# A change to a kernel

A Trainium2 kernel in raw Bass. Each change is traced through the code before it is run; then its result is given, and at the end why.

## The inputs

From the reference program:

~~~python
D_MODEL = 1024
BATCH = 1
SEQ = 1024
DEPTH = 1
DEC_BATCH = 1
DEC_SEQ = 32
PAST_LEN = 512
CHUNK = 64
N_META = 16
Q_BLOCK = 128
META_PAD = Q_BLOCK - N_META
RET_HEADS = 4
RET_QK_DIM = D_MODEL // 8
RET_V_DIM = D_MODEL // 4
RET_QK_W = RET_HEADS * RET_QK_DIM
RET_V_W = RET_HEADS * RET_V_DIM
FOX_HEADS = 8
FOX_DIM = D_MODEL // 8
FOX_W = FOX_HEADS * FOX_DIM
D_FF = 4 * D_MODEL
ROPE_BASE = 10000.0
EPS = 1e-6
NEG_INF = -1e30
IN_SIZES = (RET_QK_W, RET_QK_W, RET_V_W, RET_V_W, FOX_W, FOX_W, FOX_W, FOX_HEADS, D_MODEL, D_MODEL)
IN_W = 2 * RET_QK_W + 2 * RET_V_W + 3 * FOX_W + FOX_HEADS + 2 * D_MODEL
kernel_name = "hybrid_retention_fox_stream_step"
_drawn_inputs = setup_inputs
def setup_inputs(seed: int = 0) -> dict:
    key = jax.random.key(seed)
    ks = jax.random.split(key, 20)
    nrm = jax.random.normal
    x_prompt = nrm(ks[0], (BATCH, SEQ, D_MODEL), jnp.float32)
    x_sample = nrm(ks[1], (DEC_BATCH, DEC_SEQ, D_MODEL), jnp.float32)
    state_ret = 0.3 * nrm(ks[2], (DEPTH, DEC_BATCH, RET_HEADS, RET_QK_DIM, RET_V_DIM), jnp.float32)
    cache_fox_k = nrm(ks[3], (DEPTH, DEC_BATCH, PAST_LEN, FOX_HEADS, FOX_DIM), jnp.float32)
    cache_fox_v = nrm(ks[4], (DEPTH, DEC_BATCH, PAST_LEN, FOX_HEADS, FOX_DIM), jnp.float32)
    b_forget = jnp.linspace(1.0, 5.0, FOX_HEADS, dtype=jnp.float32)[None, :] + 0.1 * nrm(ks[5], (DEPTH, FOX_HEADS), jnp.float32)
    cache_fox_logf = jax.nn.log_sigmoid(
        b_forget[:, None, None, :] + 0.5 * nrm(ks[6], (DEPTH, DEC_BATCH, PAST_LEN, FOX_HEADS), jnp.float32))
    meta_tokens = nrm(ks[7], (N_META, D_MODEL), jnp.float32)
    norm1_g = 1.0 + 0.02 * nrm(ks[8], (DEPTH, D_MODEL), jnp.float32)
    w_in = nrm(ks[9], (DEPTH, D_MODEL, IN_W), jnp.float32) * D_MODEL ** -0.5
    q_norm_g = 1.0 + 0.02 * nrm(ks[10], (DEPTH, FOX_DIM), jnp.float32)
    k_norm_g = 1.0 + 0.02 * nrm(ks[11], (DEPTH, FOX_DIM), jnp.float32)
    ret_gn_g = 1.0 + 0.02 * nrm(ks[12], (DEPTH, RET_V_W), jnp.float32)
    w_ret_out = nrm(ks[13], (DEPTH, RET_V_W, D_MODEL), jnp.float32) * RET_V_W ** -0.5
    w_fox_out = nrm(ks[14], (DEPTH, FOX_W, D_MODEL), jnp.float32) * FOX_W ** -0.5
    w_o = nrm(ks[15], (DEPTH, D_MODEL, D_MODEL), jnp.float32) * D_MODEL ** -0.5
    norm2_g = 1.0 + 0.02 * nrm(ks[16], (DEPTH, D_MODEL), jnp.float32)
    w_ff1 = nrm(ks[17], (DEPTH, D_MODEL, D_FF), jnp.float32) * D_MODEL ** -0.5
    w_ff2 = nrm(ks[18], (DEPTH, D_FF, D_MODEL), jnp.float32) * D_FF ** -0.5
    return {"x_prompt": x_prompt, "x_sample": x_sample, "state_ret": state_ret,
            "cache_fox_k": cache_fox_k, "cache_fox_v": cache_fox_v, "cache_fox_logf": cache_fox_logf,
            "meta_tokens": meta_tokens, "norm1_g": norm1_g, "w_in": w_in, "b_forget": b_forget,
            "q_norm_g": q_norm_g, "k_norm_g": k_norm_g, "ret_gn_g": ret_gn_g,
            "w_ret_out": w_ret_out, "w_fox_out": w_fox_out, "w_o": w_o, "norm2_g": norm2_g,
            "w_ff1": w_ff1, "w_ff2": w_ff2}
def setup_inputs(seed=0):
    import zlib
    import numpy as np
    out = dict(_drawn_inputs(seed))
    spreads = {}
    factors = {'q_norm_g': 186.898, 'ret_gn_g': 22.17, 'norm2_g': 9.279}
    for name, (base, spread) in spreads.items():
        noise = np.random.default_rng([zlib.crc32(name.encode()), seed]).standard_normal(out[name].shape)
        drawn = base * np.exp(spread * noise) if base else spread * noise
        out[name] = __import__('jax').numpy.asarray(drawn.astype(out[name].dtype))
    for name, factor in factors.items():
        out[name] = (out[name] * factor).astype(out[name].dtype)
    return out
~~~

## The kernel

This version passes the check below. Parts that the changes do not touch are left out, as marked.

~~~python
from contextlib import ExitStack
import concourse.bass as bass
from concourse import mybir
F32 = mybir.dt.float32
F32R = mybir.dt.float32r
ALU = mybir.AluOpType
ACT = mybir.ActivationFunctionType
AX = mybir.AxisListType
P = 128
D = 1024
KC = D // P
SEQ = 1024
NT = SEQ // P
NS = 32
NM = 16
NPAST = 512
NC = NPAST // P
TOUT = SEQ + NS
TALL = TOUT + NM
TPAD = (NT + 1) * P
NQ = NT + 1
FH = 8
RH = 4
RV = 256
EPS = 1e-6
SCALE = float(P) ** -0.5
NEG = -1e30
W_RQ, W_RV, W_RG, W_FQ, W_FK, W_FV, W_FF, W_GA, W_GB = 0, 1024, 2048, 3072, 4096, 5120, 6144, 6152, 7176
UNIT = 1024
NB = 2
def hybrid_step(nc, x_prompt, x_sample, state_ret, cache_k, cache_v, cache_logf, meta, norm1_g, w_in,
# ... lines 32 to 35 left out
    def sb(name, shape, dt=F32, stack=ctx):
        return stack.enter_context(nc.sbuf_tensor(name, shape, dt))
    def sem(name):
        return ctx.enter_context(nc.semaphore(name))
# ... lines 40 to 48 left out
    win = w_in.rearrange("l (k p) n -> p (l k) n", p=P)
# ... lines 50 to 86 left out
    stat = sb("stat", [P, 8, 18])
    gnT = sb("gn_gain", [P, KC])
    mx = sb("neg_max", [P, 2])
    lsum = sb("row_sum", [P, 2])
    linv = sb("row_sum_inv", [P, 2])
    bfT = sb("b_forget_col", [FH, 1])
    def arena(sizes):
# ... lines 94 to 114 stand in the diff
        ("rv_rows_sb", [P, NT, RV], F32), ("rv_rows_m", [NM, RV], F32), ("rv_rows_s", [NS, RV], F32),
        ("y_raw", [P, NQ, RV], F32), ("bn_stats", [P, NQ, 8], F32), ("ret_gate_T", [P, 2, TOUT], F32),
        ("attention_end", [P, 312], F32), ("sample_state", [P, RV], F32), ("rqT", [P, TALL], F32),
        ("rkT", [P, TALL], F32), ("decay", [P, 264], F32)])
    _, _, _, araw0, _, mtmp, _, araw1 = arena([
# ... lines 120 to 122 left out
    hsb, hn, xrow, g2, hsq = arena([("h_sb", [P, NQ, D], F32), ("hn_rows", [P, 2, D], F32),
# ... lines 124 to 127 left out
    pd = ctx.enter_context(nc.psum_tensor("ps_dense", [P, NB, 512], F32))
    pt = ctx.enter_context(nc.psum_tensor("ps_turn", [P, 2, 512], F32))
    ps = ctx.enter_context(nc.psum_tensor("ps_scores", [P, 3 * 512], F32))
    po = ctx.enter_context(nc.psum_tensor("ps_out", [P, 512], F32))
    w_in_s = [sem(f"w_landed{i}") for i in range(2)]
    w_hi_s = sem("w_hi_ready")
    w_lo_s = sem("w_lo_ready")
    mm_done = sem("dense_done")
    bank_free = sem("dense_read")
    const_in = sem("const_landed")
    const_ok = sem("const_ready")
    pad_ok = sem("pad_zeroed")
    x_in = [sem(f"x_landed{i}") for i in range(NQ)]
    dch = sem("dve_chain")
    a_ssq = sem("ssq_ready")
    a_root = sem("root_ready")
    v_norm = sem("rows_normed")
    t_done = [sem("turned0"), sem("turned1")]
    t_read = [sem("turn_read0"), sem("turn_read1")]
    a_hi = sem("act_hi_ready")
    a_lo = sem("act_lo_ready")
    T3 = [(0, 358), (358, 358), (716, 356)]
    O3 = [(0, 352), (352, 352), (704, 352)]
    class At:
        def __init__(self, first, step=0, i=None):
            self.first, self.step, self.i = first, step, i
        def __add__(self, k):
            return At(self.first + k, self.step, self.i)
        def __sub__(self, k):
            return self + (-k)
        def mod(self, m):
            assert self.i is None or self.step % m == 0
# ... lines 160 to 172 stand in the diff
    U_FOX, N_FOX = U_GB + 8, N_GB + 24
    U_RET, N_RET = U_FOX + 8, N_FOX + 24
    U_WO, N_WO = U_RET + 8, N_RET + 24
    U_MLP, N_MLP = U_WO + 8, N_WO + 4 * NQ
    G_N = 36
    U_END = U_MLP + 64
    A_NORM1 = 2 * NQ
    A_FOX, A_RET, A_M, A_NORM2 = A_NORM1 + 24, A_NORM1 + 48, A_NORM1 + 72, A_NORM1 + 72 + 2 * NQ
    ST_STRIP = 48
    ST_TURN = ST_STRIP * STRIPS
# ... lines 183 to 186 left out
    def load_unit(sp, u, src):
        wait(sp, w_lo_s, (u - 1).v)
        k = src.shape[1]
        sp.dma_start(raw[:, u.mod(2), :].rearrange("p (k m) -> p k m", k=k), src).then_inc(w_in_s[u.mod(2)], 16)
    def split_hi(act, u, n):
        act.wait_ge(w_in_s[u.mod(2)], At(u.first // 2, u.step // 2, u.i).times(16, 16))
        wait(act, mm_done, n.v)
        nc.scalar.copy(wh[:, ring(u), :], raw[:, u.mod(2), :]).then_inc(w_hi_s, 1)
    def split_lo(dve, u):
        dve.wait_ge(w_hi_s, (u + 1).v)
        nc.vector.tensor_tensor(wl[:, ring(u), :], raw[:, u.mod(2), :], wh[:, ring(u), :],
                                ALU.subtract).then_inc(w_lo_s, 1)
    def turned_piece(pe, n, us, c, w, part, hi=xh, lo=xl, kc=KC, m0=0, parts=3):
        if part == 0:
            wait(pe, bank_free, (n - 1).v)
# ... lines 202 to 209 left out
        if part == parts - 1:
            mm.then_inc(mm_done, 1)
    def turned_step(pe, n, us, c, w, **kw):
        turned_piece(pe, n, us, c, w, 0, parts=1, **kw)
    def strip_step(pe, n, u, i):
        wait(pe, bank_free, (n - 1).v)
        for k in range(KC):
            us = (u + k // 4).mod(4)
            a, b = (x[:, us, 256 * (k % 4):256 * (k % 4) + 256] for x in (wh, wl))
            t = slice(i * P, i * P + P)
            for q, (lhs, rhs) in enumerate(((xh, b), (xl, a), (xh, a))):
# ... lines 221 to 234 stand in the diff
        link(dve, nc.vector.tensor_tensor(e, rr, rr, ALU.mult), chain)
        link(dve, nc.vector.tensor_tensor(t, e, v, ALU.mult), chain)
        link(dve, nc.vector.tensor_scalar(e, t, -0.5, 1.5, ALU.mult, ALU.add), chain)
        link(dve, nc.vector.scalar_tensor_tensor(o, rr, scale, e, ALU.mult, ALU.mult), chain)
    def turn_rows_pe(pe, rows_ap, i, a_base, norm_base):
        pe.wait_ge(v_norm, norm_base + i + 1)
        for g in range(2):
            wait(pe, a_lo, a_base + max(2 * i + g - 1, 0))
            for c in range(4):
                mm = nc.tensor.transpose(pt[:, g, c * P:c * P + P],
                                         rows_ap[:, i % 2, (4 * g + c) * P:(4 * g + c + 1) * P], ident[:])
            mm.then_inc(t_done[g], 1)
    def resplit_hi(j, src):
        c, w = O3[j]
        for k in range(KC):
            nc.scalar.copy(xh[:, k, c:c + w], src[k][:, c:c + w]).then_inc(a_hi, 1)
    def resplit_lo(dve, j, src, base):
        c, w = O3[j]
        for k in range(KC):
            dve.wait_ge(a_hi, base + KC * j + k + 1)
            nc.vector.tensor_tensor(xl[:, k, c:c + w], src[k][:, c:c + w], xh[:, k, c:c + w], ALU.subtract).then_inc(a_lo, 1)
        if j == 2:
            dve.wait_ge(a_lo, base + 3 * KC)
    def third_of(i):
        return min(2, (P * (i + 1) - 1) // O3[0][1])
    def third_last(j):
        return (O3[j][0] + O3[j][1] - 1) // P
    LAST_TURNS = [[[], [], []], [[0], [1], []], [[2], [3], [4]]]
    m_rows = [mT[:, k, :] for k in range(KC)]
    ret_rows = [(araw0, araw1)[k // 3][:, k % 3, :] for k in range(6)] + [rgT[:, e, :] for e in range(2)]
    def act_cols(x, i, g):
        return x[:, 4 * g:4 * g + 4, i * P:i * P + P]
    def turn_rows_act(act, i, t_base):
# ... lines 268 to 274 stand in the diff
                                    act_cols(xh, i, g), ALU.subtract).then_inc(a_lo, 1)
    def att_groups():
        out = []
# ... lines 278 to 311 left out
    def read_group(eng_copy, g):
# ... lines 313 to 323 left out
        if full:
            n = len(full)
            last = eng_copy(pT[:, full[0]:full[0] + n, 0:width],
                            pt[:, bank, 0:n * width].rearrange("p (b w) -> p b w", b=n))
        for x, b in enumerate(blocks):
            k = prob_block(j, b)[1]
# ... lines 330 to 336 stand in the diff
    D_GQ, D_COL = P, 2 * P
    C_KP, C_KM, C_KS, C_GP, C_GS = range(5)
    RT_GROUPS = [(e, [(e, 4 * z + x, P) for x in range(4)]) for e in range(2) for z in range(2)]
    RT_GROUPS.append((None, [(0, NT, P), (1, NT, P)]))
    bf_in = sem("b_forget_landed"); ms_ok = sem("mean_square_ready"); small_in = sem("small_landed"); ssq_v = sem("strip_mean_square"); ncr_zero = sem("negc_rows_zero")
    yz_ok = sem("ret_pad_set"); hz_ok = sem("h_pad_zero"); ld_g = sem("gain_landed"); y_rd = sem("y_turn_read")
    strip_ok = sem("strip_ready")
    ssq2 = sem("strip_ssq")
# ... lines 345 to 364 stand in the diff
    def _(sp):
        sp.dma_start(ident[:], c_ident).then_inc(const_in, 16)
        def load_xrows(i):
            sp.dma_start(xt[:, i, :], xp[i * P:(i + 1) * P, :]).then_inc(x_in[i], 16)
        for i in range(3):
# ... lines 370 to 380 stand in the diff
        sp.dma_start(xt[NS:NS + NM, NT, :], meta).then_inc(x_in[NT], 16)
        cols = [W_FQ, W_FK, W_FV, W_RV]
# ... lines 383 to 390 stand in the diff
            sp.dma_start(dst, src).then_inc(small_in, 16)
        for s in range(2, 4):
            strip_units(At(U_STRIP + 2 * s), slice(W_FQ + 256 * s, W_FQ + 256 * s + 256))
        for kind in range(1, 4):
            with sp.Fori(0, 2) as i:
                for s in range(2):
                    strip_units(At(U_STRIP + 8 * kind + 2 * s, 4, i), bass.ds(i * 512 + (cols[kind] + 256 * s), 256))
        def load_qk(h):
            hc = bass.ds(h.times(P), P)
            for dst, src in ((qrow[:], pq[NM:, hc].rearrange("(i p) d -> p i d", p=P)), (qsrow[:], sq[:, hc]),
                             (krow[:], pk[NM:, hc].rearrange("(i p) d -> p i d", p=P)), (kmrow[:], pk[0:NM, hc]),
                             (ksrow[:], sk[:, hc]), (kcrow[:], ck[:, hc].rearrange("(i p) d -> p i d", p=P))):
                sp.dma_start(dst, src).then_inc(ld_qk, 16)
        def load_v(h):
            hc = bass.ds(h.times(P), P)
            for dst, src in ((vrow[:], pv[NM:, hc].rearrange("(i p) d -> p i d", p=P)), (vmrow[:], pv[0:NM, hc]),
                             (vsrow[:], sv[:, hc]), (vcrow[:], cv[:, hc].rearrange("(i p) d -> p i d", p=P))):
                sp.dma_start(dst, src).then_inc(ld_v, 16)
            row = negc[:, bass.ds(h.v, 1), :].rearrange("a b n -> a (b n)")
            sp.dma_start(ncr[0:2, :].bitcast(F32), row.bitcast(F32)).then_inc(ld_n, 16)
# ... lines 411 to 541 left out
        sp.wait_ge(stored, ST_RET)
        sp.wait_ge(r_sto, RH * 64)
    @block.gpsimd
    def _(pool):
        nc.gpsimd.memset(xt[:, NT, :], 0.0).then_inc(pad_ok, 1)
        def store_strip(s, prompt, sample, c, normed, n=None):
            if normed:
                pool.wait_ge(strip_ok, (s + 1).v)
            else:
                pool.wait_ge(bank_free, (n + NQ).v)
            src = rows[:, s.mod(2)]
            pool.dma_start(prompt[NM:, c].rearrange("(i p) d -> p i d", p=P), src[:, 0:NT, :]).then_inc(stored, 16)
            pool.wait_ge(stored, s.times(ST_STRIP, 16))
            pool.dma_start(sample[:, c], src[0:NS, NT, :]).then_inc(stored, 16)
            pool.dma_start(prompt[0:NM, c], src[NS:NS + NM, NT, :]).then_inc(stored, 16)
            pool.wait_ge(stored, s.times(ST_STRIP, ST_STRIP))
        def store_logf():
            pool.wait_ge(nc_ok, 1)
            pool.dma_start(negc.rearrange("a h n -> h a n").bitcast(F32), nchl[:].bitcast(F32)).then_inc(lf_st, 16)
            pool.wait_ge(lf_r, 1)
            pool.dma_start(plf[NM:, :].rearrange("(i p) h -> p i h", p=P), lfr[:, 0:NT, :]).then_inc(lf_st, 16)
# ... lines 563 to 571 stand in the diff
                    store_strip(At(4 * kind + s, 2, i), p_rows, s_rows, bass.ds(i * 512 + 256 * s, 256), kind == 1,
                                At(N_STRIP + NQ * (4 * kind + s), 2 * NQ, i))
            if kind == 1:
                nc.gpsimd.memset(ncr[:].bitcast(F32), 0.0).then_inc(ncr_zero, 1)
        def row_of(x, h, m=1, k=0):
            return x[bass.ds(h.times(m, k), 1)].rearrange("a p n -> (a p) n")
        with pool.Fori(0, FH // 2) as i:
            for b in range(2):
                h = At(b, 2, i)
                pool.wait_ge(unit_v, h.times(1, 1))
                pool.dma_start(row_of(rot, h), stage[:, b, :]).then_inc(stored, 16)
                pool.wait_ge(stored, h.times(64, ST_TURN + 16))
                pool.wait_ge(bank_free, h.times(9, N_TURN + 6))
                pool.dma_start(row_of(gates, h, 3, 0), stage[:, 1 - b, 0:TOUT]).then_inc(stored, 16)
                pool.wait_ge(stored, h.times(64, ST_TURN + 32))
                pool.wait_ge(o_read, h.times(9, O0 + 9))
                pool.dma_start(row_of(foxT, h), fst[:]).then_inc(stored, 16)
                pool.wait_ge(stored, h.times(64, ST_TURN + 48))
                pool.wait_ge(bank_free, h.times(9, N_TURN + 9))
                pool.dma_start(row_of(gates, h, 3, 1), stage[:, b, 0:TOUT]).then_inc(stored, 16)
# ... lines 592 to 594 left out
        def ret_head(r, gb):
# ... lines 596 to 608 left out
            pool.wait_ge(r_tr, r.times(5, 5))
# ... lines 610 to 617 left out
        pool.wait_ge(a_lo, A_M)
        nc.gpsimd.memset(hsb[:, NT, :], 0.0).then_inc(hz_ok, 1)
        for s in range(4):
            c = slice(256 * s, 256 * s + 256)
            pool.wait_ge(bank_free, N_WO + NQ * (s + 1))
            pool.dma_start(hrow[0:SEQ, c].rearrange("(i p) d -> p i d", p=P), hsb[:, 0:NT, c]).then_inc(h_st, 16)
            pool.dma_start(hrow[SEQ:, c], hsb[0:NS, NT, c]).then_inc(h_st, 16)
            pool.wait_ge(h_st, 32 * (s + 1))
        pool.wait_ge(v_norm, 2 * NQ)
        nc.gpsimd.memset(yT[:], 0.0).then_inc(y_zero, 1)
# ... lines 628 to 639 stand in the diff
                strip_step(pe, n + i, u, i)
        def logf_turns():
            pe.wait_ge(small_in, 80)
            for c in range(NC):
                mm = nc.tensor.transpose(pt[0:FH, 0, c * P:c * P + P], crow[:, c, :], ident[:])
            mm.then_inc(t_done[0], 1)
            pe.wait_ge(lf_ok, 1)
            for i in range(NQ):
# ... lines 648 to 656 stand in the diff
                for s in range(2):
                    strip(At(U_STRIP + 8 * kind + 2 * s, 4, i), At(N_STRIP + NQ * (4 * kind + s), 2 * NQ, i))
        T_READ0 = (1, 1)
        def tgroup(h, g):
# ... lines 661 to 674 left out
        def scores(h, j):
            pe.wait_ge(e_done, h.times(9, E0 + j))
# ... lines 677 to 747 left out
        def ret_a(r, c):
            c0, m = CH[c]
# ... lines 750 to 753 left out
        def ret_b(r, c):
            c0, m = CH[c]
# ... lines 756 to 773 left out
        def ret_head(r, fox):
# ... lines 775 to 789 left out
            for q, (e, tiles) in enumerate(RT_GROUPS):
# ... lines 791 to 794 left out
                mm.then_inc(r_t, 1)
# ... lines 796 to 798 left out
            pe.wait_ge(r_tr, r.times(5, 5))
# ... lines 800 to 802 left out
        with pe.Fori(0, 2) as i:
            for q in range(4):
                pe.wait_ge(w_lo_s, At(U_RET + q + 1, 4, i).v)
                for j, (c, w) in enumerate(O3):
                    if q == 0:
                        pe.wait_ge(a_lo, A_FOX + KC * (j + 1))
                    turned_step(pe, At(N_RET + 3 * q + j, 12, i), (U_RET + q) % 4, c, w)
        for s in range(4):
            u, n = At(U_WO + 2 * s), At(N_WO + NQ * s)
            pe.wait_ge(w_lo_s, (u + 2).v)
            for i in range(NQ):
                pe.wait_ge(a_lo, A_RET + KC * (third_of(i) + 1))
# ... lines 815 to 836 stand in the diff
                    for j in range(3):
# ... lines 838 to 843 stand in the diff
            for g in range(2):
                if i:
                    pe.wait_ge(y_rd, 2 * i + g - 1)
# ... lines 847 to 853 stand in the diff
                pe.wait_ge(w_lo_s, U_END - 3 + q)
                for m in range(2):
                    ff2(At(7), q, m, j, 8 * j + 2 * q + m)
                if q:
# ... lines 858 to 862 left out
    def _(act):
        def square1(i):
            act.wait_ge(x_in[i], 16 if i < NT else 32)
            wait(act, a_ssq, i - 1)
            nc.scalar.activation(xsq[:, i % 2, :], xt[:, i, :], ACT.Square, accum_out=stat[:, 0, i:i + 1]).then_inc(a_ssq, 1)
        def root1(b):
            act.wait_ge(ms_ok, b + 1)
            nc.scalar.activation(stat[:, 2, 3 * b:3 * b + 3], stat[:, 1, 3 * b:3 * b + 3], ACT.Sqrt).then_inc(a_root, 1)
# ... lines 871 to 874 left out
            square1(i)
        turn_rows_act(act, 0, (0, 0))
        turn_rows_act(act, 1, (0, 0))
# ... lines 878 to 898 stand in the diff
            nc.scalar.copy(lfr[0:NS + NM, NT, :], pt[0:NS + NM, 1, NT * FH:NQ * FH]).then_inc(lf_r, 1)
        def strip(s, root, squares):
            u, n = At(U_STRIP + 2 * s.first, 2 * s.step, s.i), At(N_STRIP + NQ * s.first, NQ * s.step, s.i)
            for j in range(2):
                split_hi(act, u + 2 + j, n)
            if root:
# ... lines 905 to 922 stand in the diff
            for s in range(2):
                strip(At(10 + s, 2, i), False, False)
        def exps(h, j):
            act.wait_ge(m_done, h.times(9, j + 1))
            m, n = (P, NM + P * (j + 1)) if j < NT else (NS, NPAST + NS)
            nc.scalar.activation(prob[0:m, j % 2, 0:n], ps[0:m, 0:n], ACT.Exp, bias=mx[0:m, j % 2:j % 2 + 1],
                                 accum_out=lsum[0:m, j % 2:j % 2 + 1]).then_inc(e_done, 1)
        def reads(h, gs):
            for g in gs:
                if GROUPS[g][2] == 1:
                    act.wait_ge(t_done[1], h.times(PER_BANK[1], T_ATT[1] + nth(g) + 1))
                    read_group(lambda o, i_: nc.scalar.copy(o, i_), g).then_inc(t_read[1], 1)
        def turn_split(h, x):
            split_hi(act, At(U_TURN + 3 * h.first + x, 3 * h.step, h.i),
                     At(N_TURN + 9 * h.first + 3 * x - 6, 9 * h.step, h.i))
# ... lines 938 to 946 stand in the diff
                    reads(h, step_groups(j - 1))
                    if j in (1, 3, 5):
                        turn_split(h, {1: 2, 3: 3, 5: 4}[j])
                reads(h, step_groups(8))
        def open_gate(x, i=None, step=0):
            act.wait_ge(g_in[x % 2], At(16 * (x // 2 + 1), 8 * step, i).v)
            nc.scalar.activation(stage[:, x % 2, 0:TOUT], stage[:, x % 2, 0:TOUT], ACT.Sigmoid).then_inc(g_ok, 1)
# ... lines 954 to 1029 left out
    def _(dve):
        ch = [At(0)]
# ... lines 1032 to 1036 left out
        def norm1_batch(b):
            dve.wait_ge(a_ssq, 3 * b + 3)
            c = slice(3 * b, 3 * b + 3)
            nc.vector.tensor_scalar(stat[:, 1, c], stat[:, 0, c], 1.0 / D, EPS, ALU.mult, ALU.add).then_inc(ms_ok, 1)
            dve.wait_ge(a_root, b + 1)
            root_end(dve, 3, 1.0, ch, 3 * b)
        def norm_row(i, src, dst, gain, t_base):
            if i >= 2:
                for g in range(2):
                    dve.wait_ge(t_done[g], t_base[g] + i - 1)
            nc.vector.scalar_tensor_tensor(dst[:, i % 2, :], src[:, i, :], stat[:, 5, i:i + 1], gain[:],
                                           ALU.mult, ALU.mult).then_inc(v_norm, 1)
# ... lines 1049 to 1056 stand in the diff
            norm_row(i, xt, xn, g1, (0, 0))
            if i:
# ... lines 1059 to 1072 stand in the diff
            dve.wait_ge(lf_e, 1)
            link(dve, nc.vector.memset(lfc[:, 0, :], 1.0), ch)
            nc.vector.scalar_tensor_tensor(lf[:], lf[:], 0.0, lfc[:, 1, :], ALU.min, ALU.subtract).then_inc(lf_ok, 1)
            dve.wait_ge(lf_ok, 1)
            one = lfc[:, 0, :]
            dve.wait_ge(t_done[0], NQ + 1)
            nc.vector.tensor_copy(cst[:, NKEY:NKEY + NPAST], pt[0:FH, 0, :]).then_inc(t_read[0], 1)
            dve.wait_ge(t_read[0], 1)
            nc.vector.tensor_tensor_scan(cst[:, 0:NM], one[:, 0:NM], lf[:, TOUT:TALL], 0.0, ALU.mult, ALU.add).then_inc(o_read, 1)
            dve.wait_ge(o_read, 1)
            link(dve, nc.vector.tensor_tensor_scan(cst[:, NM:NKEY], one[:, 0:SEQ], lf[:, 0:SEQ], cst[:, NM - 1:NM], ALU.mult, ALU.add), ch)
            link(dve, nc.vector.tensor_tensor_scan(cst[:, NKEY:NKEY + NPAST], one[:, 0:NPAST], cst[:, NKEY:NKEY + NPAST], 0.0, ALU.mult, ALU.add), ch)
            link(dve, nc.vector.tensor_tensor_scan(cst[:, NKEY + NPAST:], one[:, 0:NS], lf[:, SEQ:TOUT], cst[:, NKEY + NPAST - 1:NKEY + NPAST], ALU.mult, ALU.add), ch)
            link(dve, nc.vector.tensor_scalar(nchl[:, 0, :], cst[:], -1.0, None, ALU.mult), ch)
            nc.vector.scalar_tensor_tensor(nchl[:, 1, :], cst[:], -1.0, nchl[:, 0, :], ALU.mult, ALU.subtract).then_inc(nc_ok, 1)
        def strip(s, gain=None, scale=None):
            u, n = At(U_STRIP + 2 * s.first, 2 * s.step, s.i), At(N_STRIP + NQ * s.first, NQ * s.step, s.i)
# ... lines 1090 to 1097 stand in the diff
                    continue
                if i == 0:
                    dve.wait_ge(ssq2, s.v)
                    nc.vector.tensor_scalar(stat[:, 1, :], stat[:, 0, :], 1.0 / P, EPS, ALU.mult, ALU.add).then_inc(ssq_v, 1)
                if i == 1:
                    dve.wait_ge(a_root, (s + 3).v)
                    root_end(dve, 18, scale, ch)
                if 1 <= i <= 3:
                    for x in range(3 * i - 3, 3 * i):
                        for e in range(2):
                            r = rows[:, 1 - s.mod(2), x, e * P:e * P + P]
# ... lines 1109 to 1124 stand in the diff
                strip(At(10 + s, 2, i))
        def maxes(h, j):
            dve.wait_ge(s_done, h.times(9, j + 1))
            m, n = (P, NM + P * (j + 1)) if j < NT else (NS, NPAST + NS)
            nc.vector.tensor_reduce(mx[0:m, j % 2:j % 2 + 1], ps[0:m, 0:n], AX.X, ALU.max, negate=True).then_inc(m_done, 1)
        def scale_probs(h, j):
            dve.wait_ge(e_done, h.times(9, E0 + j + 1))
            m, n = (P, NM + P * (j + 1)) if j < NT else (NS, NPAST + NS)
            link(dve, nc.vector.reciprocal(linv[0:m, j % 2:j % 2 + 1], lsum[0:m, j % 2:j % 2 + 1]), ch)
            nc.vector.tensor_scalar(prob[0:m, j % 2, 0:n], prob[0:m, j % 2, 0:n], linv[0:m, j % 2:j % 2 + 1], None,
                                    ALU.mult).then_inc(p_done, 1)
        def reads(h, gs):
            for g in gs:
                if GROUPS[g][2] == 0:
                    dve.wait_ge(t_done[0], h.times(PER_BANK[0], T_ATT[0] + nth(g) + 1))
                    read_group(lambda o, i_: nc.vector.tensor_copy(o, i_), g).then_inc(t_read[0], 1)
        def out_read(h, j):
            dve.wait_ge(o_done, h.times(9, j + 1))
            if j == 0:
                dve.wait_ge(stored, h.times(64, ST_TURN))
# ... lines 1145 to 1148 left out
        def turn_read(h, t):
# ... lines 1150 to 1153 left out
            if j == 0:
                dve.wait_ge(stored, h.times(64, ST_TURN + (-32, 0, 16)[x]))
            dve.wait_ge(mm_done, (n + 1).v)
            z = pd[:, n.mod(NB), 0:w]
            if x:
                nc.vector.tensor_copy(stage[:, slot, c:c + w], z).then_inc(bank_free, 1)
# ... lines 1160 to 1163 left out
            nc.vector.tensor_tensor(tmp[64:P, 1, 0:w], z[0:64], sinT[0:64, c:c + w], ALU.mult).then_inc(bank_free, 1)
            dve.wait_ge(bank_free, (n + 1).v)
            ins = nc.vector.tensor_tensor(stage[:, slot, c:c + w], tmp[:, 0, 0:w], tmp[:, 1, 0:w], ALU.add)
            if j == 2:
                ins.then_inc(unit_v, 1)
        c0 = ch[0]
        with dve.Fori(0, FH // 2) as i:
            for b in range(2):
                h = At(b, 2, i)
# ... lines 1173 to 1181 stand in the diff
                    scale_probs(h, j - 1)
                    maxes(h, j)
                    if j in (2, 5, 8):
                        turn_read(h, {2: 3, 5: 5, 8: 7}[j])
                    reads(h, step_groups(j - 1))
# ... lines 1187 to 1195 left out
        ch[0] = At(c0.first + 9 * FH)
# ... lines 1197 to 1230 left out
        def ret_head(r, fox):
# ... lines 1232 to 1267 left out
            for i in range(NQ):
                m = P if i < NT else NS
                ins = nc.vector.tensor_scalar(yraw[0:m, i, :], yraw[0:m, i, :], bns[0:m, i, 6:7], stat[0:m, 5, i:i + 1],
# ... lines 1271 to 1275 left out
            for q, (e, tiles) in enumerate(RT_GROUPS):
                dve.wait_ge(r_t, r.times(5, q + 1))
                gain = lambda ee: gnT[:, bass.ds(r.times(2, ee), 1)]
                if e is not None:
                    t0 = tiles[0][1] * P
                    ins = nc.vector.scalar_tensor_tensor(rgT[:, e, t0:t0 + 512], pt[:, q % 2, :], gain(e),
                                                         rgT[:, e, t0:t0 + 512], ALU.mult, ALU.mult)
                else:
                    for ee in range(2):
                        ins = nc.vector.scalar_tensor_tensor(rgT[:, ee, SEQ:TOUT], pt[:, q % 2, P * ee:P * ee + NS],
# ... lines 1286 to 1405 left out
def shape_constants():
# ... lines 1407 to 1412 left out
    inv = (f(10000.0) ** (-np.arange(half, dtype=f) / f(half))).astype(f)
    ang = (pos[:, None] * inv[None, :]).astype(f)
    cos, sin = np.cos(ang).astype(f).T, np.sin(ang).astype(f).T
    cosT = np.concatenate([cos, cos], 0)
    sinT = np.concatenate([sin, -sin], 0)
# ... lines 1418 to 1447 left out
~~~

## The check

Each version is built for the chip and then run in the instruction-level simulator with its race detector on. The run must end, and the outputs must be finite and agree with the reference within bounds. A version can fail by a data race, a semaphore race, a deadlock, NaN or inf, wrong values, a read of memory that it has not written, or a refusal by the build. The simulator fills memory that was never written with NaN and refuses most reads of bytes that still belong to an earlier tile.

## Change 1, to the kernel above

~~~diff
--- before.py
+++ after.py
@@ -94,21 +94,22 @@
         with ExitStack() as s:
             return [sb(n, shape, dt, s) for n, shape, dt in sizes]
     xt, xn, g1, xsq = arena([("x_rows", [P, NQ, D], F32), ("xn_rows", [P, 2, D], F32), ("norm1_bc", [P, D], F32), ("x_squares", [P, 2, D], F32)])
-    lfc, cosT, sinT, rows, gq, gk, cst, crow, lfr, nchl, junk, lf = arena([
+    lfc, cosT, sinT, gq, gk, cst, crow, lfr, nchl, _, junk, lf, _, rows = arena([
         ("lf_tmp", [FH, 2, TALL], F32), ("cos", [P, TALL], F32), ("sin", [P, TALL], F32),
-        ("strip_rows", [P, 2, NQ, 256], F32), ("gq_bc", [P, P], F32), ("gk_bc", [P, P], F32),
-        ("cumsum", [FH, TALL + NPAST], F32), ("cache_lf_rows", [P, NC, FH], F32),
-        ("logf_rows", [P, NQ, FH], F32), ("negc_hl", [FH, 2, SEQ + NM + NPAST + NS], F32R), ("row_squares", [P, 18, P], F32), ("logf_T", [FH, TALL], F32)])
-    (stage, _, _, prob, fst, pT, kcT, rtmp, kT, qrow, qsrow, krow, kmrow, ksrow, kcrow, ncr, vrow, vmrow, vsrow, vcrow,
-     qT) = arena([
+        ("gq_bc", [P, P], F32), ("gk_bc", [P, P], F32), ("cumsum", [FH, TALL + NPAST], F32),
+        ("cache_lf_rows", [P, NC, FH], F32), ("logf_rows", [P, NQ, FH], F32),
+        ("negc_hl", [FH, 2, SEQ + NM + NPAST + NS], F32R), ("norm1_end", [P, 4936], F32),
+        ("row_squares", [P, 18, P], F32), ("logf_T", [FH, TALL], F32), ("values_end", [P, 208], F32), ("strip_rows", [P, 2, NQ, 256], F32)])
+    (stage, _, _, prob, qT, pT, kcT, rtmp, kT, qrow, qsrow, krow, kmrow, ksrow, kcrow, ncr, vrow, vmrow, vsrow, vcrow,
+     fst) = arena([
         ("stage", [P, 2, TALL], F32), ("cos_kept", [P, TALL], F32), ("sin_kept", [P, TALL], F32),
-        ("probs", [P, 2, SEQ + NM], F32), ("fox_stage", [P, TOUT], F32), ("probsT", [P, NT + 1, P], F32),
+        ("probs", [P, 2, SEQ + NM], F32), ("fqT", [P, TOUT], F32), ("probsT", [P, NT + 1, P], F32),
         ("fkcT", [P, NPAST], F32), ("rot_tmp", [P, 2, 2, 360], F32), ("fkT", [P, SEQ + NM + NS], F32),
         ("fq_rows", [P, NT, P], F32), ("fq_rows_s", [NS, P], F32), ("fk_rows", [P, NT, P], F32),
         ("fk_rows_m", [NM, P], F32), ("fk_rows_s", [NS, P], F32), ("fk_rows_c", [P, NC, P], F32),
         ("negc_rows", [P, SEQ + NM + NPAST + NS], F32R), ("fv_rows", [P, NT, P], F32), ("fv_rows_m", [NM, P], F32), ("fv_rows_s", [NS, P], F32),
         ("fv_rows_c", [P, NC, P], F32),
-        ("fqT", [P, TOUT], F32)])
+        ("fox_stage", [P, TOUT], F32)])
     (_, mT, state, sTd, kd, qg, rvrow, rvm, rvs, yraw, bns, rgT, _, s0s, rqT, rkT, dec) = arena([
         ("stage_kept", [P, 2, TALL], F32), ("merged_T", [P, KC, TOUT], F32), ("ret_state", [P, RV], F32),
         ("scores_T", [P, 2, P], F32), ("k_decayed", [P, 2, P], F32), ("q_decayed", [P, 2, P], F32),
@@ -160,13 +161,11 @@
             return self.first % m
         def times(self, m, plus=0):
             return At(self.first * m + plus, self.step * m, self.i).v
-        def over(self, m):
-            assert self.i is None or self.step % m == 0
-            return At(self.first // m, self.step // m, self.i)
         @property
         def v(self):
             return self.first if self.i is None else self.i * self.step + self.first
     STRIPS = 16
+    U_FF, N_FF = 2, NQ
     U_STRIP, N_STRIP = 1, 3
     U_TURN, N_TURN = U_STRIP + 2 * STRIPS, N_STRIP + NQ * STRIPS
     U_GB, N_GB = U_TURN + 3 * FH, N_TURN + 9 * FH
@@ -221,14 +220,10 @@
                 mm = nc.tensor.matmul(pd[:, n.mod(NB), 0:256], lhs[:, k, t], rhs,
                                       start=(k == 0 and q == 0), stop=(k == KC - 1 and q == 2))
         mm.then_inc(mm_done, 1)
-    def strip_src(w, c):
-        return [w[:, 4 * j:4 * j + 4, c] for j in range(2)]
     def link(dve, ins, chain):
         ins.then_inc(dch, 1)
         chain[0] = chain[0] + 1
         dve.wait_ge(dch, chain[0].v)
-    def root_start(dve, src, w, inv, chain):
-        link(dve, nc.vector.tensor_scalar(stat[:, 1, 0:w], src, inv, EPS, ALU.mult, ALU.add), chain)
     def root_end(dve, w, scale, chain, c0=0):
         v, r, rr, e, t, o = (stat[:, x, c0:c0 + w] for x in (1, 2, 3, 4, 6, 5))
         link(dve, nc.vector.reciprocal(rr, r), chain)
@@ -268,7 +263,7 @@
         for g in range(2):
             act.wait_ge(t_done[g], t_base[g] + i + 1)
             nc.scalar.copy(act_cols(xh, i, g), pt[:, g, :].rearrange("p (c t) -> p c t", c=4)).then_inc(a_hi, 1)
-    def turn_rows_dve(dve, i, h_base, l_base=None):
+    def turn_rows_dve(dve, i, h_base):
         for g in range(2):
             dve.wait_ge(a_hi, h_base + 2 * i + g + 1)
             nc.vector.tensor_tensor(act_cols(xl, i, g), pt[:, g, :].rearrange("p (c t) -> p c t", c=4),
@@ -330,7 +325,6 @@
             if k != P:
                 last = eng_copy(pT[0:k, b, 0:width], pt[0:k, bank, x * width:x * width + width])
         return last
-    ATT = FH * 9
     E0, O0 = 1, 1
     CH = [(TOUT, NM)] + [(i * P, P) for i in range(NT)] + [(SEQ, NS)]
     NCH = len(CH)
@@ -345,20 +339,20 @@
     unit_v = sem("rotated_ready")
     g_ok = sem("gate_open")
     stored = sem("stored")
-    lf_raw = sem("logf_raw"); lf_e = sem("logf_exp"); lf_ok = sem("logf_ready"); lf_c = sem("cache_logf_landed")
-    lf_T = sem("logf_turned"); lf_r = sem("logf_rows_ready"); nc_ok = sem("negc_ready"); lf_st = sem("logf_stored")
+    lf_raw = sem("logf_raw"); lf_e = sem("logf_exp"); lf_ok = sem("logf_ready");
+    lf_r = sem("logf_rows_ready"); nc_ok = sem("negc_ready"); lf_st = sem("logf_stored")
     ld_qk = sem("qk_landed"); ld_v = sem("v_landed"); ld_n = sem("negc_landed")
     s_done = sem("scores_done"); m_done = sem("max_done"); e_done = sem("exp_done"); p_done = sem("probs_ready")
-    o_done = sem("out_done"); o_read = sem("out_read"); f_done = sem("fox_head_ready")
+    o_done = sem("out_done"); o_read = sem("out_read");
     ld_r = sem("ret_qk_landed"); ld_rv = sem("ret_v_landed"); ld_s = sem("ret_gate_landed")
     r_a = sem("ret_scores_done"); r_ad = sem("ret_scores_read"); r_b = sem("ret_out_done"); r_bd = sem("ret_out_read")
-    r_t = sem("ret_turned"); r_tr = sem("ret_turn_read"); r_n = sem("ret_normed"); r_ok = sem("ret_head_ready")
+    r_t = sem("ret_turned"); r_tr = sem("ret_turn_read"); r_n = sem("ret_normed");
     r_v = sem("ret_var_ready"); r_g = sem("ret_gate_open"); r_sto = sem("ret_stored")
     ar_in = sem("ret_out_back"); f_in = sem("fox_landed")
     g_in = [sem("gate_landed0"), sem("gate_landed1")]
     m_ok = sem("merged_ready"); x2_in = [sem("x_again0"), sem("x_again1")]; g2_in = sem("norm2_landed")
-    h_ok = sem("h_ready"); h_st = sem("h_stored"); hb_in = [sem("h_back0"), sem("h_back1")]
-    u_relu = sem("relu_ready"); u_sq = sem("u_ready"); u_hi = sem("u_hi_ready"); u_lo = sem("u_lo_ready")
+    h_st = sem("h_stored"); hb_in = [sem("h_back0"), sem("h_back1")]
+    u_relu = sem("relu_ready"); u_hi = sem("u_hi_ready"); u_lo = sem("u_lo_ready")
     y_zero = sem("y_T_zero"); y_st = [sem("y_stored0"), sem("y_stored1")]
     block = ctx.enter_context(nc.Block())
     @block.sync
@@ -370,11 +364,10 @@
             load_xrows(i)
         sp.dma_start(maskf[:], c_mask).then_inc(const_in, 16)
         sp.dma_start(g1[:], norm1_g[0].partition_broadcast(P)).then_inc(const_in, 16)
-        for i in range(3, 6):
+        for i in range(3, 5):
             load_xrows(i)
-        load_unit(sp, At(0), win[:, :, W_FF:W_FF + P])
-        sp.dma_start(bfT[:], b_forget.rearrange("a h -> h a")).then_inc(bf_in, 16)
-        for i in range(6, NT):
+            load_unit(sp, At(i - 3), win[:, 4 * (i - 3):4 * (i - 3) + 4, W_FQ:W_FQ + 256])
+        for i in range(5, NT):
             load_xrows(i)
         sp.wait_ge(pad_ok, 1)
         sp.dma_start(xt[0:NS, NT, :], xs).then_inc(x_in[NT], 16)
@@ -383,8 +376,9 @@
         def strip_units(u, c):
             for j in range(2):
                 load_unit(sp, u + j, win[:, 4 * j:4 * j + 4, c])
-        for s in range(2):
-            strip_units(At(U_STRIP + 2 * s), slice(W_FQ + 256 * s, W_FQ + 256 * s + 256))
+        load_unit(sp, At(U_FF), win[:, :, W_FF:W_FF + P])
+        sp.dma_start(bfT[:], b_forget.rearrange("a h -> h a")).then_inc(bf_in, 16)
+        strip_units(At(U_STRIP + 2), slice(W_FQ + 256, W_FQ + 512))
         sp.wait_ge(a_lo, A_NORM1)
         for dst, src in ((crow[:], clf.rearrange("(c p) h -> p c h", p=P)), (gq[:], q_norm_g[0].partition_broadcast(P)),
                          (gk[:], k_norm_g[0].partition_broadcast(P)), (cosT[:], c_cos), (sinT[:], c_sin)):
@@ -563,9 +557,10 @@
             pool.dma_start(slf, lfr[0:NS, NT, :]).then_inc(lf_st, 16)
             pool.dma_start(plf[0:NM, :], lfr[NS:NS + NM, NT, :]).then_inc(lf_st, 16)
             pool.wait_ge(lf_st, 64)
-        store_logf()
         for s in range(4):
             store_strip(At(s), pq, sq, slice(256 * s, 256 * s + 256), True)
+            if s == 0:
+                store_logf()
         for kind, (p_rows, s_rows) in ((1, (pk, sk)), (2, (pv, sv)), (3, (prv, srv))):
             with pool.Fori(0, 2) as i:
                 for s in range(2):
@@ -628,12 +623,17 @@
     @block.tensor
     def _(pe):
         pe.wait_ge(const_in, 48)
+        for i in range(4):
+            turn_rows_pe(pe, xn, i, 0, 0)
+        pe.wait_ge(w_lo_s, 2)
+        for i in range(NQ):
+            if i + 4 < NQ:
+                turn_rows_pe(pe, xn, i + 4, 0, 0)
+            pe.wait_ge(a_lo, 2 * i + 2)
+            strip_step(pe, At(i), At(0), i)
+        pe.wait_ge(w_lo_s, U_FF + 1)
         for j, (c, w) in enumerate(T3):
-            for i in ((0, 1, 2, 3, 4), (5, 6, 7), (8,))[j]:
-                turn_rows_pe(pe, xn, i, 0, 0)
-            pe.wait_ge(a_lo, 6 * j + 6)
-            pe.wait_ge(w_lo_s, 1)
-            turned_step(pe, At(j), 0, c, w)
+            turned_step(pe, At(N_FF + j), U_FF % 4, c, w)
         def strip(u, n):
             pe.wait_ge(w_lo_s, (u + 2).v)
             for i in range(NQ):
@@ -648,9 +648,9 @@
                 w = P if i < NT else NS + NM
                 mm = nc.tensor.transpose(pt[0:w, 1, FH * i:FH * i + FH], lf[:, i * P:i * P + w], ident[0:FH, 0:FH])
             mm.then_inc(t_done[1], 1)
-        for s in range(4):
+        for s in range(1, 4):
             strip(At(U_STRIP + 2 * s), At(N_STRIP + NQ * s))
-            if s == 0:
+            if s == 1:
                 logf_turns()
         for kind in range(1, 4):
             with pe.Fori(0, 2) as i:
@@ -815,22 +815,19 @@
                 strip_step(pe, n + i, u, i)
                 if s == 3 and i >= 4:
                     turn_rows_pe(pe, hn, i - 4, A_M, NQ)
-        for i in range(5, NQ):
-            turn_rows_pe(pe, hn, i, A_M, NQ)
-        def ff1(g):
-            for q in range(4):
+        def ff1(g, q, j):
+            c, w = O3[j]
+            if j == 0:
                 pe.wait_ge(w_lo_s, g.times(8, U_MLP + q + 1))
-                for j, (c, w) in enumerate(O3):
-                    if q == 0:
-                        pe.wait_ge(a_lo, A_M + 2 * (third_last(j) + 1))
-                    turned_step(pe, At(N_MLP + G_N * g.first + 3 * q + j, G_N * g.step, g.i), (U_MLP + q) % 4, c, w)
+            turned_step(pe, At(N_MLP + G_N * g.first + 3 * q + j, G_N * g.step, g.i), (U_MLP + q) % 4, c, w)
         def ff2(g, q, m, j, step):
             c, w = O3[j]
             turned_step(pe, At(N_MLP + G_N * g.first + 12 + step, G_N * g.step, g.i), (U_MLP + q) % 4, c, w,
                         hi=uh, lo=ul, kc=4, m0=m * P)
-        with pe.Fori(0, 7) as i:
-            g = At(0, 1, i)
-            ff1(g)
+        def group(g, first_unit=True):
+            for q in range(0 if first_unit else 1, 4):
+                for j in range(3):
+                    ff1(g, q, j)
             for q in range(4):
                 pe.wait_ge(w_lo_s, g.times(8, U_MLP + 5 + q))
                 for m in range(2):
@@ -838,6 +835,14 @@
                         if q == 0 and m == 0:
                             pe.wait_ge(u_lo, g.times(12, 10 + j))
                         ff2(g, q, m, j, 6 * q + 3 * m + j)
+        for j in range(3):
+            for i in ((5,), (6, 7), (8,))[j]:
+                turn_rows_pe(pe, hn, i, A_M, NQ)
+            pe.wait_ge(a_lo, A_M + 2 * (third_last(j) + 1))
+            ff1(At(0), 0, j)
+        group(At(0), False)
+        with pe.Fori(0, 6) as i:
+            group(At(1, 1, i))
         def turn_y(i):
             w = P if i < NT else NS
             pe.wait_ge(bank_free, N_MLP + 7 * G_N + 12 + 8 * (third_of(i) + 1))
@@ -847,7 +852,9 @@
                 for c in range(4):
                     mm = nc.tensor.transpose(pt[0:w, g, c * P:c * P + P], yT[:, 4 * g + c, i * P:i * P + w], ident[:])
                 mm.then_inc(t_done[g], 1)
-        ff1(At(7))
+        for q in range(4):
+            for j in range(3):
+                ff1(At(7), q, j)
         for j in range(3):
             pe.wait_ge(u_lo, 7 * 12 + 10 + j)
             for q in range(4):
@@ -878,21 +885,23 @@
         root1(1)
         square1(6)
         turn_rows_act(act, 2, (0, 0))
+        split_hi(act, At(0), At(0))
+        split_hi(act, At(1), At(0))
         square1(7)
-        split_hi(act, At(0), At(0))
         turn_rows_act(act, 3, (0, 0))
         square1(8)
         turn_rows_act(act, 4, (0, 0))
         root1(2)
-        turn_rows_act(act, 5, (0, 0))
-        split_hi(act, At(1), At(0))
-        split_hi(act, At(2), At(0))
-        for i in range(6, NQ):
+        for i in range(5, NQ):
             turn_rows_act(act, i, (0, 0))
-        act.wait_ge(lf_raw, 1)
-        nc.scalar.activation(lfc[:, 0, :], lfc[:, 1, :], ACT.Exp, scale=-1.0).then_inc(e_done, 1)
-        act.wait_ge(e_done, 1)
-        nc.scalar.activation(lfc[:, 1, :], lfc[:, 0, :], ACT.Ln, bias=1.0).then_inc(lf_e, 1)
+        split_hi(act, At(U_FF), At(0))
+        split_hi(act, At(U_STRIP + 2), At(0))
+        split_hi(act, At(U_STRIP + 3), At(N_FF))
+        def log_gates():
+            act.wait_ge(lf_raw, 1)
+            nc.scalar.activation(lfc[:, 0, :], lfc[:, 1, :], ACT.Exp, scale=-1.0).then_inc(e_done, 1)
+            act.wait_ge(e_done, 1)
+            nc.scalar.activation(lfc[:, 1, :], lfc[:, 0, :], ACT.Ln, bias=1.0).then_inc(lf_e, 1)
         def logf_rows():
             act.wait_ge(t_done[1], NQ + 1)
             nc.scalar.copy(lfr[:, 0:NT, :], pt[:, 1, 0:NT * FH].rearrange("p (i h) -> p i h", h=FH)).then_inc(t_read[1], 1)
@@ -905,18 +914,21 @@
                 act.wait_ge(ssq_v, s.v)
                 nc.scalar.activation(stat[:, 2, :], stat[:, 1, :], ACT.Sqrt).then_inc(a_root, 1)
             if squares:
-                for i in range(NQ):
-                    act.wait_ge(bank_free, (n + i + 1).v)
-                    for e in range(2):
-                        ins = nc.scalar.activation(junk[:, 2 * i + e, :], rows[:, s.mod(2), i, e * P:e * P + P], ACT.Square,
-                                                   accum_out=stat[:, 0, 2 * i + e:2 * i + e + 1])
-                ins.then_inc(ssq2, 1)
-        strip(At(0), False, True)
+                head_squares(s, n)
+        def head_squares(s, n):
+            for i in range(NQ):
+                act.wait_ge(bank_free, (n + i + 1).v)
+                for e in range(2):
+                    ins = nc.scalar.activation(junk[:, 2 * i + e, :], rows[:, s.mod(2), i, e * P:e * P + P], ACT.Square,
+                                               accum_out=stat[:, 0, 2 * i + e:2 * i + e + 1])
+            ins.then_inc(ssq2, 1)
+        head_squares(At(0), At(0))
+        log_gates()
+        strip(At(1), True, True)
         logf_rows()
         with act.Fori(0, 3) as i:
             for s in range(2):
-                strip(At(1 + s, 2, i), True, True)
-        strip(At(7), True, True)
+                strip(At(2 + s, 2, i), True, True)
         strip(At(8), True, False)
         strip(At(9), False, False)
         with act.Fori(0, 3) as i:
@@ -938,9 +950,7 @@
         with act.Fori(0, FH // 2) as i:
             for b in range(2):
                 h = At(b, 2, i)
-                reads(h, range(4))
-                act.wait_ge(stored, ST_TURN)
-                reads(h, range(4, 6))
+                reads(h, range(6))
                 exps(h, 0)
                 for j in range(1, 9):
                     exps(h, j)
@@ -1049,8 +1059,11 @@
         def forget_read(j):
             c, w = T3[j]
             dve.wait_ge(bf_in, 16)
-            dve.wait_ge(mm_done, j + 1)
-            nc.vector.tensor_scalar(lf[:, c:c + w], pd[0:FH, j % NB, 0:w], bfT[:, 0:1], None, ALU.add).then_inc(bank_free, 1)
+            dve.wait_ge(mm_done, N_FF + j + 1)
+            nc.vector.tensor_scalar(lf[:, c:c + w], pd[0:FH, (N_FF + j) % NB, 0:w], bfT[:, 0:1], None, ALU.add).then_inc(bank_free, 1)
+        def strip_read(s, n, i):
+            dve.wait_ge(mm_done, (n + i + 1).v)
+            nc.vector.tensor_copy(rows[:, s.mod(2), i, :], pd[:, (n + i).mod(NB), 0:256]).then_inc(bank_free, 1)
         for i in range(NQ):
             if i % 3 == 0:
                 norm1_batch(i // 3)
@@ -1059,14 +1072,19 @@
                 turn_rows_dve(dve, i - 1, 0)
             if i == 3:
                 split_lo(dve, At(0))
-            if i == 6:
-                forget_read(0)
                 split_lo(dve, At(1))
-                split_lo(dve, At(2))
+            if i >= 5:
+                strip_read(At(0), At(0), i - 5)
         turn_rows_dve(dve, NQ - 1, 0)
+        for i in range(4, NQ):
+            strip_read(At(0), At(0), i)
+            if i in (6, 7):
+                split_lo(dve, At(i - 4))
+        forget_read(0)
+        split_lo(dve, At(U_STRIP + 3))
         forget_read(1)
         forget_read(2)
-        dve.wait_ge(bank_free, 3)
+        dve.wait_ge(bank_free, N_FF + 3)
         nc.vector.scalar_tensor_tensor(lfc[:, 1, :], lf[:], -1.0, lf[:], ALU.mult, ALU.max).then_inc(lf_raw, 1)
         def logf_rest():
             dve.wait_ge(small_in, 80)
@@ -1090,8 +1108,7 @@
             for i in range(NQ):
                 if i == 0:
                     wait(dve, stored, s.times(ST_STRIP, -ST_STRIP) if s.i is not None or s.first > 1 else 0)
-                dve.wait_ge(mm_done, (n + i + 1).v)
-                nc.vector.tensor_copy(rows[:, s.mod(2), i, :], pd[:, (n + i).mod(NB), 0:256]).then_inc(bank_free, 1)
+                strip_read(s, n, i)
                 if i in (4, 5):
                     split_lo(dve, u + (i - 2))
                 if gain is None:
@@ -1109,16 +1126,17 @@
                             ins = nc.vector.scalar_tensor_tensor(r, r, stat[:, 5, 2 * x + e:2 * x + e + 1], gain[:], ALU.mult, ALU.mult)
                 if i == 3:
                     ins.then_inc(strip_ok, 1)
-        strip(At(0))
-        logf_rest()
-        for first, gain, scale in ((1, gq, SCALE), (5, gk, 1.0)):
-            c0 = ch[0]
-            with dve.Fori(0, 2) as i:
-                ch[0] = At(c0.first, 10, i)
-                for s in range(2):
-                    strip(At(first + s, 2, i), gain, scale)
-                assert ch[0].first == c0.first + 10
-            ch[0] = At(c0.first + 20)
+        for s in range(1, 5):
+            strip(At(s), gq, SCALE)
+            if s == 1:
+                logf_rest()
+        c0 = ch[0]
+        with dve.Fori(0, 2) as i:
+            ch[0] = At(c0.first, 10, i)
+            for s in range(2):
+                strip(At(5 + s, 2, i), gk, 1.0)
+            assert ch[0].first == c0.first + 10
+        ch[0] = At(c0.first + 20)
         strip(At(9))
         with dve.Fori(0, 3) as i:
             for s in range(2):
@@ -1173,9 +1191,7 @@
                 ch[0] = At(c0.first + 9 * b, 18, i)
                 reads(h, range(3))
                 turn_read(h, 0)
-                reads(h, range(3, 4))
-                dve.wait_ge(stored, ST_TURN)
-                reads(h, range(4, 6))
+                reads(h, range(3, 6))
                 maxes(h, 0)
                 turn_read(h, 1)
                 for j in range(1, 9):
~~~

### Trace

Step 1. Hunks in order.
- Arena 2 is reordered: `rows` goes last and `norm1_end`/`values_end` pads appear. In arena 3 `qT` and `fst` swap places.
- `over` is removed; `U_FF, N_FF = 2, NQ` is added.
- `strip_src`, `root_start`, `l_base`, `ATT` and several semaphores are removed.
- SP: units 0, 1 become strip 0 and are loaded among the x rows. Unit 2 is the forget gate, then `bfT`, then units 3 and 4.
- Pool: `store_logf()` moves after strip 0's store.
- PE: strip 0 is interleaved with the row turns, the gate takes n = 9..11, and `logf_turns` follows strip 1. The MLP's `ff1`/`group` are restructured.
- ACT: the split order changes; `head_squares` and `log_gates` are split out; two `reads` calls lose their `stored` wait.
- DVE: `strip_read` is added inside the norm loop, the gate is read after strip 0, `logf_rest()` follows strip 1, and a `stored` wait goes.

Step 2. Arena 2 in bytes: lfc 0..8576, cos ..12864, sin ..17152, gq ..17664, gk ..18176, cst ..24512, crow ..24640, lfr ..24928, nchl ..37600, pad 19744 ..57344, junk ..66560, lf ..70848, pad ..71680, rows ..90112. Arena 1 is 36864+8192+4096+8192 = 57344. So `rows`, `junk` and `lf` lie above every norm-1 buffer, and strip 0 may be read into `rows` while `xt` is live. The sum for the whole SBUF cannot be formed from the printed lines.

Step 3. Arena 3: prob 17152..25472, qT ..29696, pT ..34304, kcT ..36352, rtmp ..42112, kT ..46400, row loads ..58176, ncr ..64512, v rows ..71680, fst ..75904. Only `fst` now shares bytes with `rows`. Is it guarded with the `ST_TURN` waits gone from the reads? `out_read` still has `dve.wait_ge(stored, h.times(64, ST_TURN))` at j == 0, so the first write comes after all 16 strips' stores. `kcT` now lies over nchl, whose DMA is waited for by `pool.wait_ge(lf_st, 64)` before strip 1's stores. The waits ahead of `load_qk` are left out.

Step 4. `rgT` in arena 4 spans 66208..74656, so it shares 71680..74656 with `fst` instead of `qT`. The waits on the first `rgT` write are in left-out lines; no finding rests on them.

Step 5. Unit ring. Loads wait w_lo_s ≥ u-1: unit 2 waits 1, unit 3 waits 2, unit 4 waits 3. `split_hi` of 0..3 fills slots 0..3. Unit 4 refills slot 0 after mm_done 9, when strip 0 is over. Units 5, 6 refill slots 1, 2 after mm_done 12, when the gate is over. No slot is overwritten early.

Step 6. Could the interleaving deadlock? PE turns rows 0..3 and waits w_lo_s 2, which DVE gives at i = 3; ACT splits 0 and 1 after turning row 2. PE turns row 4 with v_norm 5 and a_lo 8 from DVE i = 4, then runs step 0. DVE i = 5 passes mm_done 1. A middle trip: DVE i = 7 needs mm_done 3. PE needs row 6 turned (v_norm 7, a_lo 12, both from i = 6) and bank_free 1. Last: DVE i = 8 needs mm_done 4; PE's turn of row 7 needs a_lo 14, given at i = 7. Row 8 is turned before step 4, with a_lo 16 from i = 8. Afterwards `split_lo(At(2))` needs w_hi_s 3; ACT reaches it once row 8 is turned. Every wait is met.

Step 7. Gate banks: n = 9, 10, 11 use banks 1, 0, 1, and `(N_FF + j) % NB` reads the same. bank_free reaches 12 and `dve.wait_ge(bank_free, N_FF + 3)` asks 12. Strip 1 starts at N_STRIP + 9 = 12. The counts agree.

Step 8. `head_squares(At(0), At(0))` writes stat[:, 0]. Is norm 1 still reading that row? ACT has already passed `root1(2)`, which needs ms_ok 3, sent by the DVE reads. For strip 1, ssq_v 1 and a_root 3 + 1 = 4 match `(s + 3).v`.

Step 9. Who orders `gq` for strip 1? SP writes it by DMA after `sp.wait_ge(a_lo, A_NORM1)`, with `.then_inc(small_in, 16)`. Before the change DVE ran `strip(At(0))` without a gain, then `logf_rest()`, whose first line is `dve.wait_ge(small_in, 80)`, and only then strips with `gq`. After it the order is:
`for s in range(1, 5): strip(At(s), gq, SCALE)` and then `if s == 1: logf_rest()`.
So strip 1 reads `gain[:]` = gq at i = 1, 2, 3, in `scalar_tensor_tensor(r, r, stat[...], gain[:], ...)`, before DVE has waited on small_in.

Step 10. Does another chain close it? DVE's waits up to there are mm_done 13..16, ssq2 1, a_root 4, dch, bank_free 12, lf_raw's inputs and w_hi_s 5. PE waits `small_in, 80` only in `logf_turns`, after its strip 1 (mm_done 21), so mm_done 14 carries nothing of it. ACT's squares and root never wait on small_in. `bf_in` and `w_in_s` belong to other DMAs issued before these. The Trainium skill's DMA page says DMAs through one engine or queue are not ordered in completion, and that only the completion semaphore at its full increment shows the data has landed. Even the issue of the gq DMA is not ordered before the read: SP's wait on a_lo 18 has no edge back to DVE. The DMA write of bytes 17152..17664 and DVE's read are unordered on every schedule.

Step 11. The same small_in group covers crow, gk, cosT and sinT. crow is read by PE after its own wait; gk and cosT are read by DVE after `logf_rest`. Only gq is exposed.

Step 12. `store_logf` after strip 0: strip_ok 1 comes in DVE's strip 1 at i = 3 without needing it. nc_ok comes after strip 1, and strip 2's `rows` wait on stored 48 is met by strip 0's store. No cycle.

Step 13. MLP: a_lo targets A_M + 6, 12, 18 follow turns of rows ≤5, ≤7 and 8. Groups are 0, then 1..6 in the loop, then 7, so the matmul numbers are unchanged.

Step 14. Ranking: the unordered gq read is certain in the printed lines and comes early. Should the DMA land in time, values would be right, yet the race detector should still report it. Wrong gain values are only a possible consequence. The forecast is a data race on `gq_bc` between SP's DMA write and DVE's strip 1.

Verdict before the run: it fails with a data race (chance of passing: 6 in 100).

### Result

The version passed the check.

## Why change 1 passed

A near version failed with a data race:

~~~text
RaceCondition: Single-core race (core 0)
READ(strip_rows) without proper synchronization with prior op WRITE(fv_rows_c) that updates v_landed to 64, but this READ only waited on v_landed >= 0. Both are SDMA packets (numbered per (queue, engine) ring, over the whole run, in the order their producers registered them): prior is packets on HWDGE queue of SP (qSPDynamicHW) engines 0,1,2,3,4,5,6,7,8,9,10,11,12,13,14,15 (#63 on engine 0); current is packets on SWDGE queue 0 (qPoolDynamic) engines 0,1,2,3,4,5,6,7,8,9,10,11,12,13,14,15 (#46 on engine 0): different DMA queues, and nothing but a waited semaphore orders packets across queues. Re [cut]
[cut]
~~~

From that version to this one:

~~~diff
--- before.py
+++ after.py
@@ -95,10 +95,10 @@
             return [sb(n, shape, dt, s) for n, shape, dt in sizes]
     xt, xn, g1, xsq = arena([("x_rows", [P, NQ, D], F32), ("xn_rows", [P, 2, D], F32), ("norm1_bc", [P, D], F32), ("x_squares", [P, 2, D], F32)])
-    lfc, cosT, sinT, gq, gk, cst, crow, lfr, nchl, _, junk, lf, rows = arena([
+    lfc, cosT, sinT, gq, gk, cst, crow, lfr, nchl, _, junk, lf, _, rows = arena([
         ("lf_tmp", [FH, 2, TALL], F32), ("cos", [P, TALL], F32), ("sin", [P, TALL], F32),
         ("gq_bc", [P, P], F32), ("gk_bc", [P, P], F32), ("cumsum", [FH, TALL + NPAST], F32),
         ("cache_lf_rows", [P, NC, FH], F32), ("logf_rows", [P, NQ, FH], F32),
         ("negc_hl", [FH, 2, SEQ + NM + NPAST + NS], F32R), ("norm1_end", [P, 4936], F32),
-        ("row_squares", [P, 18, P], F32), ("logf_T", [FH, TALL], F32), ("strip_rows", [P, 2, NQ, 256], F32)])
+        ("row_squares", [P, 18, P], F32), ("logf_T", [FH, TALL], F32), ("values_end", [P, 208], F32), ("strip_rows", [P, 2, NQ, 256], F32)])
     (stage, _, _, prob, qT, pT, kcT, rtmp, kT, qrow, qsrow, krow, kmrow, ksrow, kcrow, ncr, vrow, vmrow, vsrow, vcrow,
      fst) = arena([
~~~

The arithmetic that matters most is at the `rows` boundary. Arena 3's value rows end at byte 71680 (`fv_rows_c` is 69632..71680). In this version `lf` ends at 70848, `values_end` adds 208 × 4 = 832 bytes, and `rows` starts at 71680. The near version lacked that pad, so `rows` started at 70848 and shared 832 bytes with `fv_rows_c`. Its message names that pair: Pool's store reading `strip_rows` against SP's write of `fv_rows_c`, on different DMA queues, with `v_landed` not waited on. The pad makes the two disjoint. Only `fst` now overlaps `rows` in arena 3, and `dve.wait_ge(stored, h.times(64, ST_TURN))` stands in `out_read` at j == 0, so the removed waits are not missed.

The early `gq` read is also ordered. ACT's `strip(At(1), True, True)` runs `split_hi` for units 5 and 6 before its Sqrt. SP issues both loads after `gq`. DVE waits for that Sqrt's `a_root` 4 before `gain[:]`. By the Trainium skill's DMA page, a semaphore increment lands only after every earlier write of that SDMA engine. Both 128-partition transfers use 16 engines, so a full count for unit 5 implies `gq` has landed.

On a chip. No chip run of this version is shown, and a pass in the simulator leaves that open.

The trace in hindsight. The forecast was wrong. Step 10 failed: it wrote that `w_in_s` belongs to "other DMAs issued before these" and followed only the squares and the root on ACT. `strip` on ACT begins with `split_hi(act, u + 2 + j, n)`; with u = 3 that is units 5 and 6, loaded by `strip_units(At(U_STRIP + 2 * s)...)` for s = 2, after the `small_in` loop. Its `act.wait_ge(w_in_s[...])` precedes the Sqrt that gives `a_root` 4. The step cited the rule that data completion is unordered, but left out the strongly ordered increment, which supplies the missing edge. Step 9 is true as written: DVE does read `gq` before its own wait on `small_in`. Step 14 inherits the error of step 10, and in step 11 `gq` is not exposed either.

Steps 2 and 3 had the right bytes, 71680 on both sides, yet never named the pad as what separates `rows` from the value rows. Step 3 also named only `kcT` over `nchl`; 24928..37600 meets `prob`, `qT`, `pT` and `rtmp` too.

To carry over. When a read moves ahead of the wait on its DMA's semaphore, follow every wait before it, on all engines, to any later DMA from the same issuing queue with the same full set of engines. When arenas are reordered, compare the byte ends of overlaid buffers.
